# A change to a kernel

A Trainium2 kernel in raw Bass. Each change is traced through the code before it is run; then its result is given, and at the end why.

## The inputs

From the reference program:

~~~python
D_MODEL = 1024
BATCH = 1
SEQ = 256
DEPTH = 2
CHUNK = 64
N_A_LAYERS = DEPTH // 2
N_B_LAYERS = DEPTH - N_A_LAYERS
GMLP_BLOCK = 128
GMLP_WIDTH = D_MODEL
GMLP_GROUPS = 8
GMLP_GROUP_DIM = GMLP_WIDTH // GMLP_GROUPS
N_HEADS = 16
HEAD_DIM = D_MODEL // N_HEADS
LEFT_CHUNKS = 8
BAND = (LEFT_CHUNKS + 1) * CHUNK
PAD = LEFT_CHUNKS * CHUNK
REL_CLIP = 128
REL_SIZE = 2 * REL_CLIP + 1
D_FF = ((8 * D_MODEL // 3 + 127) // 128) * 128
CONV_WIDTH = 3
EPS = 1e-6
NEG_INF = -1e30
PLE_DIM = 256
SB_HEADS = 8
SB_HEAD_DIM = 64
SB_WIDTH = SB_HEADS * SB_HEAD_DIM
RW_HEADS = 8
RW_HEAD_DIM = 64
RW_WIDTH = RW_HEADS * RW_HEAD_DIM
RW_DECAY_LORA = 64
RW_AAA_LORA = 64
RW_GATE_LORA = 160
RW_GN_EPS = 64e-5
RW_IN = 3 * RW_WIDTH + RW_DECAY_LORA + RW_AAA_LORA + RW_GATE_LORA
HYB_IN = 3 * SB_WIDTH + RW_IN
HYB_OUT = SB_WIDTH + RW_WIDTH
MLA_HEADS = 16
MLA_NOPE = 64
MLA_ROPE = 32
MLA_V = 64
MLA_Q_RANK = 384
MLA_KV_RANK = 256
MLA_DOWN = MLA_Q_RANK + MLA_KV_RANK + MLA_ROPE
def setup_inputs(seed=0):
    out = dict(first_inputs(seed))
    for name, value in second_inputs(seed + 1).items():
        if name != "x":
            out[name + "_2"] = value
    return out
def setup_inputs(seed=0):
    import zlib
    import numpy as np
    out = dict(_drawn_inputs(seed))
    spreads = {}
    factors = {'a_v_norm_g': 5.007,
     'a_b_s': 7.592,
     'kv_norm_g': 8.0,
     'b_norm_g': 8.0,
     'f_conv_b': 5.26,
     'ffn_conv_b_2': 8.0,
     'ple_gate_norm_2': 5.866,
     'rw_a0_2': 4.227,
     'rw_k_k_2': 2.999,
     'rw_ln_w_2': 3.168,
     'rw_ln_b_2': 8.0,
     'mla_q_norm_2': 8.0,
     'mla_kv_norm_2': 5.198}
    for name, (base, spread) in spreads.items():
        noise = np.random.default_rng([zlib.crc32(name.encode()), seed]).standard_normal(out[name].shape)
        drawn = base * np.exp(spread * noise) if base else spread * noise
        out[name] = __import__('jax').numpy.asarray(drawn.astype(out[name].dtype))
    for name, factor in factors.items():
        out[name] = (out[name] * factor).astype(out[name].dtype)
    return out
~~~

## The kernel

This version passes the check below. Parts that the changes do not touch are left out, as marked.

~~~python
from contextlib import ExitStack
import numpy as np
import concourse.bass as bass
from concourse import mybir
F32 = mybir.dt.float32
F32R = mybir.dt.float32r
I32 = mybir.dt.int32
ALU = mybir.AluOpType
ACT = mybir.ActivationFunctionType
AX_X = mybir.AxisListType.X
P = 128
T = 256
D = 1024
KD = D // P
# ... lines 15 to 23 left out
HCON = 6 * 128 + 6 * 64
# ... lines 25 to 29 left out
DECAY = -float(np.exp(np.float64(-0.5)))
# ... lines 31 to 52 left out
N_GM, N_FF0, N_AT, N_FF1, N_FIN1, N_HY, N_FF2, N_PL0, N_ML, N_FF3, N_PL1, N_FIN2 = range(12)
EARLY = {N_GM: ("a_norm", 4), N_FF0: ("f_norm0", 2), N_AT: ("kv_norm", 3), N_FF1: ("f_norm1", 2), N_HY: ("at_norm0", 3),
         N_FF2: ("ff_norm0", 2), N_ML: ("at_norm1", 3), N_FF3: ("ff_norm1", 2)}
EARLY_AT = {n: i for i, n in enumerate(EARLY)}
SCALED_AT = {n: sum(c for m, (_, c) in EARLY.items() if m < n) for n in EARLY}
FOLDED = tuple(n for n in range(12) if n not in (N_FIN1, N_FIN2))
ADDED_BY = {n: sum(2 if m in FOLDED else 1 for m in range(n)) for n in range(12)}
# ... lines 60 to 74 left out
        return c - 4
    if c in (C0["hy"] + 9, C0["hy"] + 10):
        return 2 * C0["hy"] + 19 - c
    if C0["ml_d"] <= c < C0["ml_d"] + 3:
        return C0["ml_d"] + (c - C0["ml_d"] + 1) % 3
    if C0["ml_k"] <= c < C0["ml_q"]:
        return c + 3
    if C0["ml_q"] <= c < C0["ml_o"]:
        return c - 3
    return c
# ... lines 85 to 93 stand in the diff
            return ctx.enter_context(nc.semaphore(name))
        def sb(name, shape, dt=F32, where=ctx):
            return where.enter_context(nc.sbuf_tensor(name, shape, dt))
        raw = [sb(f"raw{i}", [P, CHUNK]) for i in range(RING)]
        w_hi = [sb(f"w_hi{i}", [P, CHUNK], F32R) for i in range(RING)]
        w_lo = [sb(f"w_lo{i}", [P, CHUNK], F32R) for i in range(RING)]
        hT = sb("hT", [P, KD, T])
        vec = sb("vec", [P, NV])
        eye_ones = sb("eye_ones", [P, 2 * P])
        rs = sb("rs", [P, T])
# ... lines 104 to 107 left out
        with ExitStack() as ph:
# ... lines 109 to 153 left out
            with ExitStack() as f:
                pl_e = sb("pl_e", [P, KD, T], where=f)
                pl_sq = sb("pl_sq", [P, KD, T], where=f)
# ... lines 157 to 176 left out
        ps = ctx.enter_context(nc.psum_tensor("ps", [P, 8, 512], F32))
        eye, ones = eye_ones[:, 0:P], eye_ones[:, P:2 * P]
        def half(bank, h):
            return ps[:, bank, T * h:T * h + T]
# ... lines 181 to 186 left out
        def rows(tile, k, n, part):
            if isinstance(k, int):
                return tile[:, k:k + n, part, :]
            return tile[:, bass.ds(k, n), part, :]
# ... lines 191 to 232 left out
            sem(n) for n in ("z_made", "log_made", "stick_made", "after_made", "arg_made", "w_made", "w_masked",
                             "sb_mixed", "sb_hi", "sb_lo")]
        (mu_ready, lora_in, w_proj, a_proj, w_arg, w_sig, a_sig, cum_made, decay_made, kk_made, kk_sq, kk_ss, kk_max,
         kk_rn, rk_made, rk_sum, factors, imdt_made, bonus_made) = [sem(n) for n in (
             "mu_ready", "lora_in", "w_proj", "a_proj", "w_arg", "w_sig", "a_sig", "cum_made", "decay_made", "kk_made",
             "kk_sq", "kk_ss", "kk_max", "kk_rn", "rk_made", "rk_sum", "factors", "imdt_made", "bonus_made")]
        mat_done = sem("mat_done")
        mat_act, mat_dve = sem("mat_act"), sem("mat_dve")
        ch_x, ch_xs, ch_u, ch_us, ch_s, ch_st, ch_y = [
            sem(n) for n in ("ch_x", "ch_xs", "ch_u", "ch_us", "ch_s", "ch_st", "ch_y")]
# ... lines 243 to 250 stand in the diff
        up_done, ml_evac, ml_rope, fold_done, kr_copied, k_evac, kv_hi, kv_lo = [
            sem(n) for n in ("up_done", "ml_evac", "ml_rope", "fold_done", "kr_copied", "k_evac", "kv_hi", "kv_lo")]
        stored = sem("stored")
        block = ctx.enter_context(nc.Block())
        def at_least(eng, s, value):
# ... lines 256 to 263 stand in the diff
            i, b = divmod(j - 3, 4)
            return slot[(1, 0, 2)[i]][:, b, :]
        def hy_bank(g):
            return g if g < 4 else g % 2
        def product_bank(i, b):
            return (2 * i + b) % 3 if i < BESIDE else 2 * ((i + 2) % 4) + b
        def early_tile(n):
            return xB if n in (N_FF1, N_HY, N_ML) else xA
        def flat(i):
            return slot[i][:].rearrange("p b t -> p (b t)")
        class Own:
            def __init__(self, eng, s):
                self.eng, self.s, self.n = eng, s, 0
            def mark(self, ins):
                ins.then_inc(self.s, 1)
                self.n += 1
                return self.n
            def wait(self, n=None):
                self.eng.wait_ge(self.s, self.n if n is None else n)
        class Chunk:
            def __init__(self, first, it=None):
                self.first, self.it, self.slot = first, it, first % RING
            def count(self, more):
                return self.first + more if self.it is None else self.it * RING + (self.first + more)
            def landed(self):
                n = 16 * (self.first // RING + 1)
                return n if self.it is None else self.it * 16 + n
            def ahead(self):
                if self.it is None and self.first + AHEAD >= NCH:
                    return None
                return Chunk(self.first + AHEAD, self.it)
# ... lines 295 to 299 left out
        def wait_up(eng, g):
            if g in ends_chunk:
                eng.wait_ge(chunk_used, ends_chunk[g] + 1)
            else:
                eng.wait_ge(up_done, g + 1 - sum(e < g for e in ends_chunk))
# ... lines 305 to 339 left out
        def _(pool):
            def add_squares(n):
                pool.wait_ge(sq_made, 4 * n + 2)
                nc.gpsimd.tensor_tensor(xt[:, 0:2, :], xt[:, 0:2, :], xt[:, 2:4, :], ALU.add).then_inc(sq_added, 1)
                if n in FOLDED:
                    pool.wait_ge(sq_made, 4 * n + 3)
                    pool.wait_ge(sq_added, ADDED_BY[n] + 1)
                    nc.gpsimd.tensor_tensor(xt[:, 0:2, :], xt[:, 0:2, :], xt[:, 4:6, :], ALU.add).then_inc(sq_added, 1)
# ... lines 348 to 353 left out
            add_squares(N_AT)
            pool.wait_ge(h_updated, 8)
            pool.dma_start(at_bias[:], rel).then_inc(bias_landed, 16)
            pool.wait_ge(sq_added, ADDED_BY[N_AT] + 2)
# ... lines 358 to 369 left out
            pool.dma_start(pl_in[:], p_t[0]).then_inc(p_landed, 16)
# ... lines 371 to 377 left out
            pool.dma_start(pl_in[:], p_t[1]).then_inc(p_landed, 16)
# ... lines 379 to 381 left out
        def _(act):
            own = Own(act, act_own)
            def split_hi(c):
                if c is None:
                    return
                act.wait_ge(raw_landed[c.slot], c.landed())
                at_least(act, chunk_used, c.count(1 - RING))
                nc.scalar.activation(w_hi[c.slot][:], raw[c.slot][:], ACT.Copy).then_inc(hi_made, 1)
            def inverse_root(dst, sums, width, made):
                own.mark(nc.scalar.activation(dst, sums, ACT.Ln, bias=col("eps"), scale=1.0 / width))
                own.wait()
                nc.scalar.activation(dst, dst, ACT.Exp, scale=-0.5).then_inc(made, 1)
# ... lines 394 to 413 left out
            def round_unit(o, dst, u):
                lo, hi = UNITS[u]
                act.wait_ge(xt_made, 8 * o + hi)
                nc.scalar.activation(dst[:, lo:hi, 0, :], xt[:, lo:hi, :], ACT.Copy).then_inc(x_hi_made, 1)
            def round_x(o, dst):
                for u in range(len(UNITS)):
                    round_unit(o, dst, u)
# ... lines 421 to 428 left out
            def ffn(f, n):
# ... lines 430 to 482 left out
                if f >= 2:
                    act.wait_ge(p_landed, 16 * (f - 1))
                    nc.scalar.activation(pl_x[:, :, 0, :], pl_in[:], ACT.Copy).then_inc(p_hi, 1)
# ... lines 486 to 530 left out
            own.mark(nc.scalar.activation(gm_x[:], ps[:, 5, 0:2], ACT.Ln, bias=col("eps"), scale=1.0 / D))
            own.wait()
            own.mark(nc.scalar.activation(gm_x[:], gm_x[:], ACT.Exp, scale=-0.5))
# ... lines 534 to 536 left out
            own.wait()
# ... lines 538 to 568 left out
            for b in range(4):
                square(N_AT, b)
            split_hi(Chunk(C0["at_k"]).ahead())
            root_norm(N_AT)
            round_x(OUT_KV, xB)
            early = EARLY[N_AT][1]
            for g in range(1, early):
                split_hi(Chunk(C0["at_k"] + g).ahead())
            def qkv_copy(g):
                act.wait_ge(chunk_used, C0["at_k"] + g + 1)
                two = ps[:, g if g < 4 else g % 2, :].rearrange("p (b t) -> p b t", b=2)
                if g < 4:
                    ins = nc.scalar.activation(at_k[:, 2 * g:2 * g + 2, :], two, ACT.Copy)
                elif g < 8:
                    ins = nc.scalar.activation(at_qT[:, 2 * (g - 4):2 * (g - 4) + 2, :], two, ACT.Copy, scale=0.125)
                else:
                    ins = nc.scalar.activation(at_v[:, :, T * (g - 8):T * (g - 7)], two, ACT.Copy)
                ins.then_inc(qkv_evac, 1)
            for g in range(5):
                if g >= early:
                    split_hi(Chunk(C0["at_k"] + g).ahead())
                else:
                    act.wait_ge(raw_scaled, SCALED_AT[N_AT] + g + 1)
                qkv_copy(g)
                if g == early - 1:
# ... lines 594 to 643 left out
            def log_parts(u):
# ... lines 645 to 648 left out
                own.mark(nc.scalar.activation(buf, z, ACT.Abs))
                own.wait()
                own.mark(nc.scalar.activation(buf, buf, ACT.Exp, scale=-1.0))
                own.wait()
# ... lines 653 to 659 left out
            def decay(dst, i, sign):
                cums = ps[:, 2:6, :].rearrange("p b (t i n) -> p b t i n", t=2, i=2)
                nc.scalar.activation(slot[dst][:].rearrange("p b (t n) -> p b t n", t=2), cums[:, :, :, i, :], ACT.Exp,
# ... lines 663 to 707 left out
            own.mark(nc.scalar.activation(slot[9][:], slot[9][:], ACT.Ln, scale=65536.0))
            own.wait()
# ... lines 710 to 727 left out
            log_parts(1)
            hy_copy(11)
            weights(0)
            split_hi(Chunk(c0 + 11).ahead())
            log_parts(2)
            weights(1)
            hy_copy(12)
            log_parts(3)
            round_sb(0)
            round_sb(1)
# ... lines 738 to 744 stand in the diff
            act.wait_ge(factors, 5)
            copy_product(0, 3)
            weights(2)
            copy_product(1, 5)
            weights(3)
            copy_product(2, 6)
            split_hi(Chunk(c0 + 12).ahead())
            round_sb(2)
# ... lines 753 to 759 stand in the diff
                nc.scalar.activation(slot[12][:, 2 * b:2 * b + 2, :],
                                     ps[:, 4 + b, :].rearrange("p (b t) -> p b t", b=2), ACT.Copy).then_inc(y_made, 1)
            for b in range(2):
                act.wait_ge(yc_made, b + 1)
                nc.scalar.activation(slot[13][:, 2 * b:2 * b + 2, :], slot[12][:, 2 * b:2 * b + 2, :],
                                     ACT.Square).then_inc(y_sq, 1)
            for b in range(2):
                act.wait_ge(y_var, b + 1)
                own.mark(nc.scalar.activation(slot[14][:, 2 * b:2 * b + 2, :],
                                              ps[:, b, :].rearrange("p (b t) -> p b t", b=2), ACT.Ln,
                                              bias=col("gn_eps")))
                own.wait()
# ... lines 772 to 779 left out
            square(N_FF2, 0)
            split_hi(Chunk(co + 2).ahead())
            for b in range(1, 4):
                square(N_FF2, b)
            split_hi(Chunk(co + 3).ahead())
            root_norm(N_FF2)
            round_x(OUT_FF2, xB)
            ffn(2, N_FF2)
            def ple(i):
                n, o = (N_PL0, OUT_PL0) if i == 0 else (N_PL1, OUT_PL1)
# ... lines 790 to 796 stand in the diff
                    else:
# ... lines 798 to 803 stand in the diff
                    c = Chunk(c0 + 1 + g)
                    if g < 3:
                        split_hi(c.ahead())
                    act.wait_ge(chunk_used, c.count(1))
                    if g >= 2:
                        act.wait_ge(h_updated, 4 * (n if i == 0 else n) + g - 1)
                    nc.scalar.activation(pl_sg[g % 2][:], ps[:, GATE_BANK[g], :].rearrange("p (b t) -> p b t", b=2),
                                         ACT.Sigmoid).then_inc(g_on, 1)
                    if g == 3:
                        nc.scalar.preload_act_table_set("natural_log_exp_and_others")
# ... lines 814 to 909 left out
        def _(dve):
            own = Own(dve, dve_own)
            def link(ins):
                own.mark(ins)
                own.wait()
            def split_lo(c):
                if c is None:
# ... lines 917 to 922 left out
            def fold_squares(n):
                dve.wait_ge(sq_made, 4 * n + 4)
                dve.wait_ge(sq_added, ADDED_BY[n] + 2)
                nc.vector.tensor_tensor(xt[:, 6:8, :], xt[:, 6:8, :], xt[:, 0:2, :], ALU.add).then_inc(sq_folded, 1)
            def refine(y, sums, width, tmp):
                link(nc.vector.tensor_tensor(tmp, y, y, ALU.mult))
                link(nc.vector.scalar_tensor_tensor(out=tmp, in0=sums, scalar=EPS * width, in1=tmp, op0=ALU.add, op1=ALU.mult))
                link(nc.vector.tensor_scalar(tmp, tmp, -0.5 / width, 1.5, ALU.mult, ALU.add))
                link(nc.vector.tensor_tensor(y, y, tmp, ALU.mult))
            def rest_x(o, dst, u):
                lo, hi = UNITS[u]
                dve.wait_ge(x_hi_made, 5 * o + u + 1)
                nc.vector.tensor_tensor(dst[:, lo:hi, 1, :], xt[:, lo:hi, :], dst[:, lo:hi, 0, :].bitcast(F32),
                                        ALU.subtract).then_inc(x_lo_made, 1)
            def rope_angles():
# ... lines 938 to 940 left out
                c2 = float(np.float32(np.round((two_pi - c1) * 2 ** 20) / 2 ** 20))
                c3 = float(np.float32(two_pi - c1 - c2))
# ... lines 943 to 945 left out
                link(nc.vector.tensor_scalar(ml_n, ml_ang, 1.0 / two_pi, col("turn"), ALU.mult, ALU.add))
                link(nc.vector.tensor_scalar(ml_n, ml_n, magic, None, ALU.add))
                link(nc.vector.tensor_scalar(ml_n, ml_n, magic, None, ALU.subtract))
                for c in (c1, c2, c3):
                    link(nc.vector.scalar_tensor_tensor(out=ml_ang, in0=ml_n, scalar=-c, in1=ml_ang, op0=ALU.mult, op1=ALU.add))
                link(nc.vector.tensor_scalar(ml_ang, ml_ang, col("phase"), None, ALU.add))
# ... lines 952 to 954 left out
            def scale_x(o, dst, gain):
                for k in range(KD):
                    nc.vector.scalar_tensor_tensor(out=xt[:, k, :], in0=hT[:, k, :], scalar=col(gain, k), in1=rs[:],
                                                   op0=ALU.mult, op1=ALU.mult).then_inc(xt_made, 1)
                    if k in rest_after:
                        rest_x(o, dst, rest_after[k])
                rest_x(o, dst, 4)
# ... lines 962 to 974 left out
            def add_quarter(b, bank):
                nc.vector.tensor_tensor(hT[:, 2 * b:2 * b + 2, :], hT[:, 2 * b:2 * b + 2, :],
                                        ps[:, bank, :].rearrange("p (b t) -> p b t", b=2),
                                        ALU.add).then_inc(h_updated, 1)
# ... lines 979 to 988 left out
            def ffn(f, n):
# ... lines 990 to 994 left out
                def convolve(acc, bank, q, off, nth):
                    for b in range(2):
                        j = q * 2 + b
                        nc.vector.scalar_tensor_tensor(out=acc[:, b, 2:T], in0=half(bank, b)[:, 0:T - 2],
                                                       scalar=dcol(f"cw{f}", j, off), in1=acc[:, b, 2:T],
                                                       op0=ALU.mult, op1=ALU.add).then_inc(tap_done, 1)
                    for b in range(2):
                        j = q * 2 + b
                        dve.wait_ge(tap_done, q * taps + (tap0 + nth + b + 1))
                        last = nc.vector.scalar_tensor_tensor(out=acc[:, b, 1:T], in0=half(bank, b)[:, 0:T - 1],
                                                              scalar=dcol(f"cw{f}", j, off + nblk),
                                                              in1=acc[:, b, 1:T], op0=ALU.mult, op1=ALU.add)
                    return last
                def product(q, par):
                    dve.wait_ge(gate_on, q + (base + 1))
                    if both:
                        dve.wait_ge(up_conv, q + (base + 1))
                        up = up_acc[par][:]
                    else:
                        up = ps[:, 2 * par, :].rearrange("p (b t) -> p b t", b=2)
                        if isinstance(q, int) and q == 0:
                            dve.wait_ge(raw_scaled, SCALED_AT[n] + 1)
                        if not isinstance(q, int) or q >= 2:
                            dve.wait_ge(hid_lo, q + (base - 1))
                    nc.vector.tensor_tensor(up_acc[par][:], up, gate_acc[par][:], ALU.mult).then_inc(prod_made, 1)
# ... lines 1020 to 1023 left out
                def pair(q, par, cu, cg, first=False):
# ... lines 1025 to 1032 left out
                    if not first:
                        product(q - 1, 1 - par)
# ... lines 1035 to 1045 left out
                product(PAIRS - 1, (PAIRS - 1) % 2)
# ... lines 1047 to 1053 left out
                if f >= 2:
                    dve.wait_ge(p_hi, f - 1)
                    nc.vector.tensor_tensor(pl_x[:, :, 1, :], pl_in[:], pl_x[:, :, 0, :].bitcast(F32),
                                            ALU.subtract).then_inc(p_lo, 1)
# ... lines 1058 to 1072 left out
                if n + 1 == N_AT:
                    split_lo(Chunk(C0["at_k"]).ahead())
            def biased_max(a, m, bias, sign):
# ... lines 1076 to 1079 left out
                for i in range(2):
                    for t, (lo, hi) in enumerate(((0, P), (P, 384))):
                        n = 4 * m + 2 * i + t
                        last = nc.vector.tensor_tensor_reduce(pr[:, i, lo:hi], ps[:, 4 + i, lo:hi], bias(i, t), sign, 3e38,
                                                              ALU.add, ALU.min, st[:, 0, n:n + 1])
# ... lines 1085 to 1125 left out
            def v_sums(g):
                dve.wait_ge(gm_evac, g + 3)
                for t in range(2):
                    own.mark(nc.vector.tensor_tensor_reduce(
                        gm_junk[:], vnat[:, t, T * g:T * g + T], vnat[:, t, T * g:T * g + T], 1.0, 0.0, ALU.mult,
                        ALU.add, gm_sum[:, 4 * t + g:4 * t + g + 1]))
                    own.wait()
# ... lines 1133 to 1136 left out
            nc.vector.tensor_reduce(gm_rs[:, 2:4], gm_sum[:].rearrange("p (t g) -> p t g", t=2), AX_X,
                                    ALU.add).then_inc(gm_sums, 1)
# ... lines 1139 to 1141 left out
            for k in range(KD):
# ... lines 1143 to 1151 left out
                link(nc.vector.scalar_tensor_tensor(
                    out=xk, in0=half(4 + k // 2, k % 2).rearrange("p (n i) -> p n i", n=2), scalar=col("a_vnorm", k),
                    in1=bsb[:, k:k + 1, :].broadcast_to([P, 2, P]), op0=ALU.mult, op1=ALU.add))
# ... lines 1155 to 1165 left out
            root(N_AT)
            refine(rs[:], half(4, 0), D, at_pr[0][:, 0, 0:T])
            scale_x(OUT_KV, xB, "kv_norm")
            early = EARLY[N_AT][1]
            def at_max(m):
                biased_max(0, m, lambda i, t: at_bias[:, 2 * m + i, P * (1 - t):T], -1.0)
            scale_early(N_AT, 0, C0["at_k"], 0)
            scale_early(N_AT, 1, C0["at_k"] + 1, 1)
            split_lo(Chunk(C0["at_k"] + 1).ahead())
            scale_early(N_AT, 2, C0["at_k"] + 2, 2)
# ... lines 1176 to 1217 left out
            for k in range(KD):
                ins = nc.vector.scalar_tensor_tensor(out=hT[:, k, :], in0=hT[:, k, :], scalar=col("fin1", k), in1=rs[:],
                                                     op0=ALU.mult, op1=ALU.mult)
                if k % 2:
                    ins.then_inc(h_updated, 1)
            nc.vector.tensor_scalar(om_mu[:], col("rw_mu", 0, 15), -1.0, 1.0, ALU.mult, ALU.add).then_inc(mu_ready, 1)
# ... lines 1224 to 1243 left out
            def add_after(u):
                dve.wait_ge(after_made, u + 1)
                nc.vector.tensor_tensor(sb_ls[u % 2][:], sb_ls[u % 2][:],
                                        ps[:, 4 + 2 * (u % 2):6 + 2 * (u % 2), 0:384], ALU.add).then_inc(arg_made, 1)
# ... lines 1248 to 1254 left out
            def shift(g):
                dve.wait_ge(hy_lin, g + 1)
                for b in range(2 if g < 7 else 1):
                    dst = mixed_block(2 * g + b)
                    last = nc.vector.scalar_tensor_tensor(out=dst[:, 1:T], in0=half(hy_bank(g), b)[:, 0:T - 1],
                                                          scalar=col("rw_mu", 2 * g + b), in1=dst[:, 1:T],
                                                          op0=ALU.mult, op1=ALU.add)
# ... lines 1262 to 1278 left out
            for t in range(2):
                dve.wait_ge(w_proj, t + 1)
                nc.vector.tensor_tensor(flat(3)[:, 512 * t:512 * t + 512], ps[:, 2 + t, :], w0b, ALU.add).then_inc(w_arg, 1)
# ... lines 1282 to 1292 left out
            for b in range(RBLK):
                own.mark(nc.vector.tensor_scalar(slot[9][:, b, :], slot[4][:, b, :], -1.0, col("rw_ka", b),
                                                 ALU.add, ALU.mult))
            own.wait()
            link(nc.vector.scalar_tensor_tensor(out=slot[1][:], in0=slot[9][:], scalar=1.0, in1=slot[1][:],
                                                op0=ALU.add, op1=ALU.mult))
# ... lines 1299 to 1309 left out
            for dst, by in ((8, 5), (4, 6), (1, 6)):
                nc.vector.tensor_tensor(slot[dst][:], slot[dst][:], slot[by][:], ALU.mult).then_inc(factors, 1)
# ... lines 1312 to 1335 left out
            def halves(i, b):
                return ps[:, product_bank(i, b), :].rearrange("p (m s) -> p m s", s=64)
            def part(d, b):
                return slot[d][:, 2 * b:2 * b + 2, :].rearrange("p b (c s) -> p (b c) s", s=64)
            def wide(mask):
                return mask.unsqueeze(1).broadcast_to([P, 8, 64])
            eye64 = hcon[:, HCON - 64:HCON]
            def masked(i, dsts):
                for b in range(2):
# ... lines 1345 to 1360 stand in the diff
            mask_weights(3)
            masked(3, ((7, m_d),))
            rest_sb(2)
            masked(4, ((10, m_dt), (15, m_ot)))
            rest_sb(3)
            masked(5, ((12, m_strict),))
            masked(6, ((13, m_incl),))
            masked(7, ((14, m_incl),))
            wait_mat(dve, 4, 4)
# ... lines 1370 to 1383 stand in the diff
            for c in range(NRCH):
                dve.wait_ge(ch_x, c + 1)
                if c == 0:
                    wait_mat(dve, 20, 2)
                nc.vector.tensor_copy(states[2], small(0)).then_inc(ch_xs, 1)
                dve.wait_ge(ch_u, c + 1)
                nc.vector.tensor_scalar(uall[:, c], small(1), -1.0, None, ALU.mult).then_inc(ch_us, 1)
                if c == NRCH - 1:
                    break
# ... lines 1393 to 1396 left out
                else:
                    link(nc.vector.tensor_tensor(states[c % 2], states[(c - 1) % 2], small(2), ALU.add))
# ... lines 1399 to 1403 left out
            for b in range(2):
                dve.wait_ge(y_rstd, b + 1)
                for k in (2 * b, 2 * b + 1):
                    own.mark(nc.vector.scalar_tensor_tensor(out=slot[15][:, k, :], in0=slot[12][:, k, :],
                                                            scalar=col("rw_lnw", k), in1=slot[14][:, k, :], op0=ALU.mult,
                                                            op1=ALU.mult))
                own.wait()
                for k in (2 * b, 2 * b + 1):
                    own.mark(nc.vector.scalar_tensor_tensor(out=slot[15][:, k, :], in0=slot[15][:, k, :],
                                                            scalar=col("rw_lnb", k), in1=slot[9][:, k, :], op0=ALU.add,
                                                            op1=ALU.add))
                own.wait()
# ... lines 1416 to 1429 left out
                    rest_early(N_FF2, g - 1)
            rest_early(N_FF2, 3)
            fold_squares(N_FF2)
            split_lo(Chunk(co + 3).ahead())
            root(N_FF2)
            scale_x(OUT_FF2, xB, "ff_norm0")
            ffn(2, N_FF2)
            def ple(i):
                n, o = (N_PL0, OUT_PL0) if i == 0 else (N_PL1, OUT_PL1)
# ... lines 1439 to 1444 stand in the diff
                    own.mark(nc.vector.scalar_tensor_tensor(out=pl_e[:, k, :], in0=half(k // 2, k % 2),
                                                            scalar=col(f"pl_norm{i}", k), in1=pl_rb[:], op0=ALU.mult,
                                                            op1=ALU.mult))
                own.wait()
                for g in range(4):
                    c = Chunk(c0 + 1 + g)
                    if g < 2:
                        split_lo(c.ahead())
                    dve.wait_ge(g_on, 4 * i + g + 1)
                    link(nc.vector.tensor_tensor(pl_sg[g % 2][:], pl_sg[g % 2][:], pl_e[:, 2 * g:2 * g + 2, :], ALU.mult))
                    nc.vector.tensor_tensor(hT[:, 2 * g:2 * g + 2, :], hT[:, 2 * g:2 * g + 2, :], pl_sg[g % 2][:],
                                            ALU.add).then_inc(h_updated, 1)
# ... lines 1457 to 1567 left out
        def _(pe):
# ... lines 1569 to 1576 left out
            def plain(out, lhsT, rhs, start=True, stop=True):
                return nc.tensor.matmul(out, lhsT, rhs, start=start, stop=stop, skip_group_check=True)
            def weight(c, i, n=1):
                return w_hi[c.slot][:, P * i:P * (i + n)], w_lo[c.slot][:, P * i:P * (i + n)]
            def keep_clock(n, bank=6):
                for _ in range(n):
                    plain(ps[:, bank, 0:P], ones, ones)
            def sum_quarters(n, quarters, idle=True):
                for b in quarters:
# ... lines 1586 to 1593 left out
                    for k in (2 * b, 2 * b + 1):
                        last = plain(half(4, 0), ones, xt[:, k, :], k == 0, k == KD - 1)
# ... lines 1596 to 1600 left out
            def sum_folded(n):
                pe.wait_ge(sq_folded, FOLD_AT[n] + 1)
                plain(half(4, 0), ones, xt[:, 6, :], True, False)
                plain(half(4, 0), ones, xt[:, 7, :], False, True).then_inc(ss_summed, 1)
            def wide_chunk(c, bank, x, ready=None, between={}, blocks=2):
                if c not in in_halves:
                    pe.wait_ge(lo_made, c.count(1))
                for k in range(KD):
                    if k in between:
                        between[k]()
                    if ready is not None:
                        ready(k, x_hi_made)
                        for part in range(2):
                            for b in range(blocks):
                                plain(half(bank, b), weight(c, 2 * k + b)[part], x[:, k, 0, :],
                                      k == 0 and b == 0 and part == 0, False)
# ... lines 1617 to 1624 left out
            def natural_chunk(c, bank, x, ready=None, between={}):
                pe.wait_ge(lo_made, c.count(1))
                for k in range(KD):
                    if k in between:
                        between[k]()
                    if ready is not None:
# ... lines 1631 to 1641 left out
            def early_ready(n):
                def ready(k, made):
                    if k % 2 == 0:
                        pe.wait_ge(raw_hi if made is x_hi_made else raw_lo, 4 * EARLY_AT[n] + k // 2 + 1)
                return ready
            def early_pair(n, ca, cb, at):
                x, ready = early_tile(n), early_ready(n)
                pe.wait_ge(lo_made, cb.count(1))
                for k in range(KD):
                    if k == at:
                        sum_folded(n)
                    ready(k, x_hi_made)
                    for bank, c in enumerate((ca, cb)):
                        for part in range(2):
                            for b in range(2):
                                plain(half(bank, b), weight(c, 2 * k + b)[part], x[:, k, 0, :],
                                      k == 0 and b == 0 and part == 0, False)
                    ready(k, x_lo_made)
                    for bank, c in enumerate((ca, cb)):
                        for b in range(2):
                            last = plain(half(bank, b), weight(c, 2 * k + b)[0], x[:, k, 1, :], False, k == KD - 1)
                        if k == KD - 1:
                            last.then_inc(chunk_used, 1)
            def ffn(f, n, o, x=xB):
                c0, base, both = C0[f"up{f}"], PAIRS * f, f < 2
                up_used = up_conv if both else prod_made
                def pair(q, par, cu, cg, ready=None):
                    if ready is None:
                        pe.wait_ge(up_used, q + (base - 1))
                    wide_chunk(cu, 2 * par, x, ready)
                    if ready is None:
                        pe.wait_ge(gate_conv, q + (base - 1))
                    wide_chunk(cg, 2 * par + 1, x)
                def down(d, c, start=False, stop=False):
                    pe.wait_ge(lo_made, c.count(1))
                    pe.wait_ge(hid_lo, d + (base + 1))
                    for b in range(KD):
                        for k in range(2):
                            if isinstance(d, int):
                                xh, xl = hid[:, 2 * d + k, 0, :], hid[:, 2 * d + k, 1, :]
                            else:
                                xh, xl = [rows(hid, d * 2 + k, 1, i).rearrange("p a t -> p (a t)") for i in range(2)]
                            last = three(half(4 + b // 2, b % 2), *weight(c, KD * k + b), xh, xl,
                                         start and k == 0 and b % 2 == 0, stop and k == 1)
# ... lines 1686 to 1692 stand in the diff
                    for j in range(2):
                        pair(it * 2 + (3 + j), (3 + j) % 2, Chunk(c0 + 6 + 2 * j, it), Chunk(c0 + 7 + 2 * j, it))
                d0 = C0[f"dn{f}"]
                down(0, Chunk(d0), start=True)
                with pe.Fori(0, 2) as it:
                    for s in range(RING):
                        down(it * RING + (1 + s), Chunk(d0 + 1 + s, it))
                down(9, Chunk(d0 + 9))
                down(10, Chunk(d0 + 10), stop=True)
            def project(name, x, ready):
# ... lines 1703 to 1711 left out
            def x_sums():
                pe.wait_ge(eye_landed, 16)
                sum_folded(N_GM)
                for t in range(2):
                    for k in (6, 7):
                        last = plain(ps[:, 5, t:t + 1], xt[:, k, P * t:P * t + P], ones[:, 0:1], k == 6 and t == 0, k == 7)
# ... lines 1718 to 1759 left out
                if m >= 2:
                    pe.wait_ge(o_lo, KD * a + m - 1)
                pt, outs = turned[a][m % len(turned[a])], [half(6 + m % 2, 0)[64 * i:64 * i + 64] for i in range(2)]
                for i in range(2):
                    plain(outs[i], v[:, 0, P * m + 64 * i:P * m + 64 * i + 64], pt[:, i, 0:T], stop=False)
                for i in range(2):
                    last = plain(outs[i][:, P:T], v[:, 1, P * m + 64 * i:P * m + 64 * i + 64], pt[:, i, T:384], start=False)
                last.then_inc(mixed, 1)
            def mixes(*ms):
                for m in ms:
# ... lines 1770 to 1776 stand in the diff
            wide_chunk(Chunk(c0 + 4), 0, xA, x_ready(OUT_Q))
            pe.wait_ge(qkv_evac, 2)
            wide_chunk(Chunk(c0 + 5), 1, xA, None, {2: lambda: scores(0), 6: lambda: scores(1)})
            pe.wait_ge(qkv_evac, 5)
            wide_chunk(Chunk(c0 + 6), 0, xA, None, {4: lambda: turn(0, 0), 5: lambda: scores(2)})
            pe.wait_ge(qkv_evac, 6)
            wide_chunk(Chunk(c0 + 7), 1, xA, None, {2: lambda: turn(0, 1), 3: lambda: scores(3), 6: lambda: turn(0, 2)})
            pe.wait_ge(qkv_evac, 7)
            natural_chunk(Chunk(c0 + 8), 0, xB, None, {1: lambda: scores(4), 5: lambda: scores(5), 6: lambda: turn(0, 3)})
            pe.wait_ge(qkv_evac, 8)
# ... lines 1787 to 1814 left out
            def stick_after(u):
                pe.wait_ge(log_made, u + 1)
                for i in range(2):
                    bank = 4 + 2 * (u % 2) + i
                    plain(ps[:, bank, 0:384], h_after, sb_l[u % 2][:, i, :], stop=False)
                    last = plain(ps[:, bank, P:T], ones, sb_l[u % 2][:, i, T:384], start=False)
# ... lines 1821 to 1842 left out
            for g in range(14):
# ... lines 1844 to 1849 left out
                if g == 0:
                    early_pair(N_HY, Chunk(c0), Chunk(c0 + 1), 5)
# ... lines 1852 to 1857 left out
                else:
                    wide_chunk(Chunk(c0 + g), hy_bank(g), xA, x_ready(OUT_HY) if g == EARLY[N_HY][1] else None,
                               stick_in.get(g, {}), blocks=1 if g == 7 else 2)
# ... lines 1861 to 1885 left out
            def product(i, lhs, rhs, needs, used=None):
                for b in range(2):
                    for j, n in needs:
                        wait_mat(pe, j, n * (b + 1))
                    if i >= BESIDE + 4:
                        wait_mat(pe, i - 4, EVACS.get(i - 4, 1) * (b + 1))
                    elif i < BESIDE and 2 * i + b >= 3:
                        j, h = divmod(2 * i + b - 3, 2)
                        wait_mat(pe, j, EVACS.get(j, 1) * (h + 1))
                    for p in (2 * b, 2 * b + 1):
                        for c in range(NRCH):
                            at = ((p % 2) * NRCH + c) * RCH
                            for hf in range(2):
                                out = ps[64 * hf:64 * hf + 64, product_bank(i, b), at:at + RCH]
                                right = eye[64 * hf:64 * hf + 64, 64 * hf:64 * hf + 64] if rhs is None else tile(rhs, hf, p, c)
                                last = plain(out, tile(lhs, hf, p, c), right)
                    last.then_inc(mat_done, 1)
            pe.wait_ge(factors, 5)
            pe.wait_ge(hy_evac, 6)
            product(0, 4, None, ())
            stick_after(2)
            product(1, 1, None, ())
            stick_after(3)
            product(2, 2, None, ())
            stick_mix(2)
            product(3, 8, 4, ())
            stick_mix(3)
            product(4, 4, 8, ())
            product(5, 1, 8, ())
            product(6, 4, 0, ())
            product(7, 1, 0, ())
            wait_mat(pe, 4, 4)
# ... lines 1918 to 1936 stand in the diff
            wait_mat(pe, 2, 2)
            def each():
                for p in range(RBLK):
                    for hf in range(2):
                        yield p, slice(64 * hf, 64 * hf + 64), hf
            def state(i, p, s):
                return flat(10)[s, 256 * i + 64 * p:256 * i + 64 * p + 64]
            co = [Chunk(C0["hy_o"] + g) for g in range(4)]
            def out_rows(g, k):
# ... lines 1946 to 1992 left out
                for k in range(4, KD):
                    if g == 0 and k % 2 == 0:
                        pe.wait_ge(ro_lo, k // 2 - 1)
                    last = out_rows(g, k)
                last.then_inc(chunk_used, 1)
            ffn(2, N_FF2, OUT_FF2)
            def ple(i):
                n, o = (N_PL0, OUT_PL0) if i == 0 else (N_PL1, OUT_PL1)
                c = Chunk(C0[f"pl_p{i}"])
# ... lines 2002 to 2008 stand in the diff
                                     k == 0, k == 1)
# ... lines 2010 to 2027 stand in the diff
                pe.wait_ge(c_evac, evacs)
                for k in ks:
                    last = plain(half(4 + j, 0), ones, xt[:, k, :], k == ks[0], k == ks[-1])
                last.then_inc(c_ss, 1)
            c0 = C0["ml_d"]
            early_pair(N_ML, Chunk(c0), Chunk(c0 + 1), 5)
            wide_chunk(Chunk(c0 + 2), 2, early_tile(N_ML), None, {5: lambda: latent_sums(1, 2)})
            for m in range(KD):
                c = Chunk(C0["ml_k"] + m // 4)
# ... lines 2037 to 2175 left out
def _constants():
    i = np.arange(P)
    s = np.arange(64)
    eye, ones = np.eye(P), np.ones((P, P))
    after = (i[:, None] > i[None, :])
# ... lines 2181 to 2189 left out
    hyc = np.concatenate([eye, ones, after, tri, head, head / 64.0, cum, cum_x] + small, 1)
# ... lines 2191 to 2272 left out
~~~

## The check

Each version is built for the chip and then run in the instruction-level simulator with its race detector on. The run must end, and the outputs must be finite and agree with the reference within bounds. A version can fail by a data race, a semaphore race, a deadlock, NaN or inf, wrong values, a read of memory that it has not written, or a refusal by the build. The simulator fills memory that was never written with NaN and refuses most reads of bytes that still belong to an earlier tile.

## Change 1, to the kernel above

~~~diff
--- before.py
+++ after.py
@@ -85,9 +85,10 @@
 LOOPED = ((2, C0["at_q"] // RING), ((C0["at_o"] + RING - 1) // RING, (C0["hy"] + 9) // RING),
           ((C0["hy"] + 10) // RING + 1, C0["ml_d"] // RING),
           ((C0["ml_o"] + RING - 1) // RING, NCH // RING), (NCH, NCH))
-BY_ACT = (0, 1, 2, 9, 11, 12, 13, 15, 17, 19, 20, 21)
+BY_ACT = (0, 1, 2, 8, 9, 11, 13, 12, 14, 15, 16, 17, 19, 20, 21)
 BY_DVE = (3, 4, 5, 6, 7, 8, 10, 14, 16, 18)
-EVACS = {4: 2, 8: 2, 14: 2, 16: 2}
+EVACS = {4: 2}
+MADE_AT = {12: 13, 13: 12}
 def build(nc, stream, x_t, vecs, wst, bsp, rel, hyc, w0, lora, mlc, pos, p_t, out):
     with ExitStack() as ctx:
         def sem(name):
@@ -243,8 +244,8 @@
         y_made, y_mean, yc_made, y_sq, y_var, y_rstd, g_proj, ro_made, ro_hi, ro_lo = [
             sem(n) for n in ("y_made", "y_mean", "yc_made", "y_sq", "y_var", "y_rstd", "g_proj", "ro_made", "ro_hi",
                              "ro_lo")]
-        p_landed, p_hi, p_lo, e_done, e_evac, e_ss, e_rs, g_on = [
-            sem(n) for n in ("p_landed", "p_hi", "p_lo", "e_done", "e_evac", "e_ss", "e_rs", "g_on")]
+        p_landed, p_hi, p_lo, e_done, e_evac, e_folded, e_ss, e_rs, g_on = [
+            sem(n) for n in ("p_landed", "p_hi", "p_lo", "e_done", "e_evac", "e_folded", "e_ss", "e_rs", "g_on")]
         ml_landed, cs_arg, cs_made, c_evac, kr_made, c_ss, c_rs, c_made, c_hi, c_lo = [
             sem(n) for n in ("ml_landed", "cs_arg", "cs_made", "c_evac", "kr_made", "c_ss", "c_rs", "c_made", "c_hi",
                              "c_lo")]
@@ -256,8 +257,9 @@
             if not isinstance(value, int) or value > 0:
                 eng.wait_ge(s, value)
         def wait_mat(eng, i, n):
-            order, s = (BY_ACT, mat_act) if i in BY_ACT else (BY_DVE, mat_dve)
-            eng.wait_ge(s, sum(EVACS.get(j, 1) * 2 for j in order[:order.index(i)]) + n)
+            for order, s in ((BY_ACT, mat_act), (BY_DVE, mat_dve)):
+                if i in order and eng is not (nc.scalar if s is mat_act else nc.vector):
+                    eng.wait_ge(s, sum(EVACS.get(j, 1) * 2 for j in order[:order.index(i)]) + n)
         def mixed_block(j):
             if j < 3:
                 return gl[:, j - 1, :] if j else wlal
@@ -738,7 +740,9 @@
             hy_copy(13)
             def copy_product(i, dst):
                 for b in range(2):
-                    act.wait_ge(mat_done, 2 * i + b + 1)
+                    act.wait_ge(mat_done, 2 * MADE_AT.get(i, i) + b + 1)
+                    if i in BY_DVE:
+                        wait_mat(act, i, b + 1)
                     nc.scalar.activation(slot[dst][:, 2 * b:2 * b + 2, :],
                                          ps[:, product_bank(i, b), :].rearrange("p (b t) -> p b t", b=2),
                                          ACT.Copy).then_inc(mat_act, 1)
@@ -753,7 +757,8 @@
             round_sb(3)
             split_hi(Chunk(c0 + 13).ahead())
             split_hi(Chunk(C0["hy_o"]).ahead())
-            for i, dst in ((9, 4), (11, 10), (12, 1), (13, 2), (15, 10), (17, 2), (19, 10), (20, 7), (21, 1)):
+            for i, dst in ((8, 1), (9, 4), (11, 10), (13, 2), (12, 1), (14, 4), (15, 10), (16, 11), (17, 2), (19, 10),
+                           (20, 7), (21, 1)):
                 copy_product(i, dst)
             act.wait_ge(ch_y, 1)
             for b in range(2):
@@ -790,7 +795,6 @@
                 c0 = C0[f"pl_p{i}"]
                 square_norm(n)
                 round_x(o, xA)
-                split_hi(Chunk(c0).ahead())
                 for b in range(4):
                     if b < 3:
                         act.wait_ge(e_done, 3 * i + b + 1)
@@ -798,6 +802,7 @@
                         act.wait_ge(chunk_used, c0 + 1)
                     nc.scalar.activation(pl_sq[:, 2 * b:2 * b + 2, :], ps[:, b, :].rearrange("p (b t) -> p b t", b=2),
                                          ACT.Square).then_inc(e_evac, 1)
+                split_hi(Chunk(c0).ahead())
                 act.wait_ge(e_ss, i + 1)
                 inverse_root(pl_rb[:], half(5, 1), D, e_rs)
                 for g in range(4):
@@ -1345,16 +1350,11 @@
                     dve.wait_ge(mat_done, 2 * i + b + 1)
                     for dst, mask in dsts:
                         nc.vector.tensor_tensor(part(dst, b), halves(i, b), wide(mask), ALU.mult).then_inc(mat_dve, 1)
-            def with_eye(i, dsts):
+            def with_eye(i, dst, factor):
                 for b in range(2):
                     dve.wait_ge(mat_done, 2 * i + b + 1)
-                    for dst, how in dsts:
-                        if how == 0:
-                            ins = nc.vector.tensor_copy(part(dst, b), halves(i, b))
-                        else:
-                            ins = nc.vector.scalar_tensor_tensor(out=part(dst, b), in0=halves(i, b), scalar=float(how),
-                                                                 in1=wide(eye64), op0=ALU.mult, op1=ALU.add)
-                        ins.then_inc(mat_dve, 1)
+                    nc.vector.scalar_tensor_tensor(out=part(dst, b), in0=halves(i, b), scalar=float(factor),
+                                                   in1=wide(eye64), op0=ALU.mult, op1=ALU.add).then_inc(mat_dve, 1)
             add_after(2)
             mask_weights(2)
             add_after(3)
@@ -1370,14 +1370,14 @@
             for b in range(2):
                 nc.vector.scalar_tensor_tensor(out=part(11, b), in0=part(10, b), scalar=-1.0, in1=wide(eye64),
                                                op0=ALU.mult, op1=ALU.add).then_inc(imdt_made, 1)
-            with_eye(8, ((1, 0), (2, 1)))
+            with_eye(8, 2, 1)
+            with_eye(10, 7, 1)
             split_lo(Chunk(c0 + 12).ahead())
-            with_eye(10, ((7, 1),))
+            with_eye(14, 7, -1)
+            with_eye(16, 15, 1)
+            with_eye(18, 4, 1)
             split_lo(Chunk(c0 + 13).ahead())
             split_lo(Chunk(C0["hy_o"]).ahead())
-            with_eye(14, ((4, 0), (7, -1)))
-            with_eye(16, ((11, 0), (15, 1)))
-            with_eye(18, ((4, 1),))
             states = [flat(10)[:, 256 * i:256 * i + 256].rearrange("p (b i) -> p b i", b=RBLK) for i in range(3)]
             small = lambda bank: ps[:, bank, 0:256].rearrange("p (b i) -> p b i", b=RBLK)
             uall = slot[11][:].rearrange("p c (b i) -> p c b i", b=RBLK)
@@ -1439,6 +1439,15 @@
                 c0 = C0[f"pl_p{i}"]
                 root(n)
                 scale_x(o, xA, f"pl_gnorm{i}")
+                for evacs, to, by in ((2, 0, 2), (4, 4, 6), (4, 4, 0)):
+                    dve.wait_ge(e_evac, 4 * i + evacs)
+                    if by == 0:
+                        own.wait()
+                    added = nc.vector.tensor_tensor(pl_sq[:, to:to + 2, :], pl_sq[:, to:to + 2, :],
+                                                    pl_sq[:, by:by + 2, :], ALU.add)
+                    if by:
+                        own.mark(added)
+                added.then_inc(e_folded, 1)
                 split_lo(Chunk(c0).ahead())
                 dve.wait_ge(e_rs, i + 1)
                 for k in range(KD):
@@ -1686,7 +1695,7 @@
                         if stop and b % 2 and b < KD - 1:
                             last.then_inc(down_bank, 1)
                     last.then_inc(chunk_used, 1)
-                early_pair(n, Chunk(c0), Chunk(c0 + 1), 2)
+                early_pair(n, Chunk(c0), Chunk(c0 + 1), 4)
                 pair(1, 1, Chunk(c0 + 2), Chunk(c0 + 3), x_ready(o))
                 pair(2, 0, Chunk(c0 + 4), Chunk(c0 + 5))
                 with pe.Fori(0, (PAIRS - 3) // 2) as it:
@@ -1770,7 +1779,7 @@
                     pe.wait_ge(qkv_evac, 9 + m // 2)
                     mix(0, m, at_v)
             c0 = C0["at_k"]
-            early_pair(N_AT, Chunk(c0), Chunk(c0 + 1), 3)
+            early_pair(N_AT, Chunk(c0), Chunk(c0 + 1), 5)
             wide_chunk(Chunk(c0 + 2), 2, early_tile(N_AT))
             wide_chunk(Chunk(c0 + 3), 3, xB, x_ready(OUT_KV))
             pe.wait_ge(qkv_evac, 1)
@@ -1918,19 +1927,19 @@
             product(8, 10, 7, ((3, 1), (4, 2)))
             product(9, 7, 10, ((3, 1), (4, 2)))
             wait_mat(pe, 7, 2)
-            product(10, 4, 1, ((8, 2), (9, 1)))
+            product(10, 4, 1, ((8, 1), (9, 1)))
             pe.wait_ge(sb_lo, 4)
             pe.wait_ge(imdt_made, 2)
-            product(11, 2, 11, ((8, 2),))
+            product(11, 2, 11, ((8, 1),))
+            product(13, 10, 7, ((10, 1), (11, 1)))
             product(12, 7, 10, ((10, 1), (11, 1)))
-            product(13, 1, None, ((12, 1),))
             product(14, 15, 2, ((13, 1),))
             product(15, 2, 15, ((13, 1),))
-            product(16, 10, 4, ((14, 2), (15, 1)))
-            product(17, 4, 10, ((14, 2), (15, 1)))
-            product(18, 2, 11, ((16, 2), (17, 1)))
-            product(19, 7, 1, ((14, 2), (12, 1)))
-            product(20, 15, 10, ((16, 2), (19, 1)))
+            product(16, 10, 4, ((14, 1), (15, 1)))
+            product(17, 4, 10, ((14, 1), (15, 1)))
+            product(18, 2, 11, ((16, 1), (17, 1)))
+            product(19, 7, 1, ((14, 1), (12, 1)))
+            product(20, 15, 10, ((16, 1), (19, 1)))
             product(21, 4, 7, ((18, 1), (20, 1)))
             for i in range(18, 22):
                 wait_mat(pe, i, 2)
@@ -2002,7 +2011,7 @@
                 pe.wait_ge(p_lo, i + 1)
                 pe.wait_ge(lo_made, c.count(1))
                 for b in range(KD):
-                    if b == 5:
+                    if b == 4:
                         sum_folded(n)
                     for k in range(2):
                         last = three(half(b // 2, b % 2), *weight(c, KD * k + b), pl_x[:, k, 0, :], pl_x[:, k, 1, :],
@@ -2010,18 +2019,17 @@
                     if b % 2 and b < KD - 1:
                         last.then_inc(e_done, 1)
                 last.then_inc(chunk_used, 1)
+                def e_sums():
+                    pe.wait_ge(e_folded, i + 1)
+                    plain(half(5, 1), ones, pl_sq[:, 4, :], True, False)
+                    plain(half(5, 1), ones, pl_sq[:, 5, :], False, True).then_inc(e_ss, 1)
                 for g in range(4):
                     if g == 3:
                         pe.wait_ge(e_rs, i + 1)
-                    early = {}
+                    early = {3: e_sums} if g == 1 else {}
                     if g == 3 and n + 1 not in EARLY:
                         early = {7: lambda: sum_quarters(n + 1, (0, 1))}
                     wide_chunk(Chunk(C0[f"pl_g{i}"] + g), GATE_BANK[g], xA, x_ready(o) if g == 0 else None, early)
-                    if g == 0:
-                        pe.wait_ge(e_evac, 4 * i + 4)
-                        for k in range(KD):
-                            last = plain(half(5, 1), ones, pl_sq[:, k, :], k == 0, k == KD - 1)
-                        last.then_inc(e_ss, 1)
             ple(0)
             def latent_sums(j, evacs):
                 ks = ((0, 1, 2), (3, 4))[j]
~~~

### Trace

1. The diff, hunk by hunk.
- `BY_ACT` gains 8, 14, 16 and puts 13 before 12; `EVACS = {4: 2}`; new `MADE_AT = {12: 13, 13: 12}`.
- New semaphore `e_folded`.
- `wait_mat` waits on both `mat_act` and `mat_dve`, except the caller's own.
- `copy_product` waits `mat_done` through `MADE_AT`, and on `mat_dve` for products in `BY_DVE`.
- ScalarE copy list gains (8,1), (14,4), (16,11); 13 precedes 12.
- ScalarE `ple`: `split_hi(Chunk(c0).ahead())` moves behind the squares.
- `with_eye` loses its copy; the `split_lo` calls move.
- VectorE `ple`: three adds fold `pl_sq` into blocks 4 and 5, then `e_folded`.
- `early_pair` positions 2 to 4 (ffn), 3 to 5 (N_AT).
- TensorE products: needs 2 to 1; product 13 becomes `(13, 10, 7, ((10, 1), (11, 1)))`, issued before 12.
- `sum_folded(n)` at `b == 4`; `e_sums` into `half(5, 1)` inside gate chunk 1 at k = 3.

2. Counts. `mat_act`: 15 entries, 2 each. Bases: 8→6, 9→8, 11→10, 13→12, 12→14, 14→16, 15→18, 16→20, 17→22, 19→24, 20→26, 21→28. The copy list follows this order. `mat_dve`: 3→0, 4→2 (four increments, two `dsts`), 5→6, 6→8, 7→10, 8→12, 10→14, 14→16, 16→18, 18→20, total 22. `with_eye` gives two increments per product in the order 8, 10, 14, 16, 18, so the bases hold. `mat_done`: TensorE issues 11, 13, 12, 14. Product 13 brings 25 and 26; `MADE_AT[13] = 12` gives 2·12+b+1 = 25, 26. Product 12 brings 27, 28, and 2·13+b+1 matches. VectorE's `with_eye` waits are for 8, 10, 14, 16, 18, whose positions are unmoved.

3. Do ScalarE and VectorE meet in one bank for 8, 14, 16? The Trainium skill, "PSUM — Partial Sum Buffer", states that two engines on one bank and quadrant collide, read against read included. For product 8, b = 0, `wait_mat(act, 8, b + 1)` skips `mat_act` and waits `mat_dve >= 13`, the increment of `with_eye(8, 2, 1)` on that bank. VectorE is then on bank b = 1, a different one. The skip rests on `eng is not nc.scalar`; the old `wait_mat(dve, 4, 4)` now depends on the same identity test. Should `act` not be `nc.scalar`, ScalarE would wait `mat_act >= 7` before producing it. The printed lines do not settle that identity.

4. Bank reuse after the swap. `BESIDE` is left out; for i ≥ `BESIDE` the bank pair is `2 * ((i + 2) % 4) + b`, which depends on i alone. Product 13 uses banks 6, 7 after product 9 and waits `wait_mat(pe, 9, b + 1)`; product 12 uses 4, 5 after product 8 and now waits both `mat_act >= 7 + b` and `mat_dve >= 13 + b`. Products 16 and 17 wait on 12 and 13 through the table bases. Every bank is released by both of its readers.

5. Values of product 13. Before, product 12 was slot7ᵀ·slot10 into slot 1, and product 13 multiplied slot 1 as `lhs` by the identity, giving (slot7ᵀ·slot10)ᵀ = slot10ᵀ·slot7. Now `product(13, 10, 7)` computes slot10ᵀ·slot7 directly, with needs on 10 (writer of slot 7) and 11 (writer of slot 10). Same matrix, into slot 2.

6. Slot overwrites against earlier readers.
- Slot 1 by copy 8: readers are products 5 and 7, earlier on TensorE than the `mat_done` of 8. The Trainium skill, "TensorE: Matmul & The Clock Gate", states that matmuls finish in program order. Copy 12 overwrites slot 1 after `mat_done` 27, past product 10.
- Slot 2 by copy 13 at `mat_done` 25: its reader, product 11, ended at 24. Its previous writer `with_eye(8, 2, 1)` was awaited by product 11.
- Slot 7 by `with_eye(14, 7, -1)` at `mat_done` 29: products 13 and 12 are done.
- Slot 10 by copy 15 at 31: likewise past both readers.
- Slot 4 by copy 14; then `with_eye(18, 4, 1)` at 37, after products 16 and 17, which awaited copy 14.
- Slot 11 by copy 16 at 33: product 11 read it long before. `uall` overwrites it after `ch_u`, which TensorE raises after `wait_mat(pe, i, 2)` for 18 to 21.
- Product 19 reads slot 1 under `(12, 1)`: `mat_act >= 15 + b`.

7. Do the moved `split_lo` calls block? `split_lo(c0 + 12)` stands after `with_eye(10)` and needs `split_hi(c0 + 12)`, which ScalarE issues before its copy list. `split_lo(c0 + 13)` and `hy_o` follow `with_eye(18)`; their `split_hi` also precede the list, as `split_hi(Chunk(C0["hy_o"]).ahead())` shows. The chunks these prepare are `AHEAD` further on, and no `product` waits on `lo_made`. The body of `stick_mix` is left out. No cycle shows.

8. The fold. Trip (2,0,2): waits `e_evac >= 4i+2`, blocks 0:2 += 2:4, marked. Trip (4,4,6): waits `4i+4`, blocks 4:6 += 6:8, marked. Trip (4,4,0): `own.wait()` covers both marks, blocks 4:6 += 0:2, and `added.then_inc(e_folded, 1)` is its only increment, since `if by:` is false. Block 4 holds 0+2+4+6 and block 5 holds 1+3+5+7, so `e_sums` gives the same total. All operands are SBUF fp32 from partition 0. For i = 1 the squares rewrite `pl_sq` after ScalarE passed `e_ss >= 1`, which follows `e_folded`.

9. Can `ple` deadlock? VectorE: `scale_x`, fold, `split_lo(Chunk(c0).ahead())`, `e_rs`. The squares need `e_done` and `chunk_used >= c0 + 1`, from the `pl_p` chunk, whose `lo_made` was produced earlier. ScalarE reaches them after `round_x(o, xA)`, which needs only `xt_made` from `scale_x`. TensorE runs gate chunk 0 and starts chunk 1 before `e_sums`; these need `lo_made` for c0+1 and c0+2, while the delayed split makes c0+`AHEAD`. `AHEAD` is left out, but the printed sequence `split_hi(Chunk(co + 2).ahead())` and the delayed `split_lo(Chunk(co + 3).ahead())` does not fix it. Even with `AHEAD` = 2, the split of c0+2 follows the fold, which needs nothing from chunk 1, so it arrives. ScalarE at `e_ss` has already issued that `split_hi`. `split_lo(Chunk(c0 + 1).ahead())` comes after `e_rs` as before and prepares c0+1+`AHEAD`, later than chunk 1.

10. Does `e_sums` disturb PSUM? Its first matmul has `start=True` on bank 5 and clears that bank's written-bits while chunk 1's group is open in `GATE_BANK[1]`. `GATE_BANK` is left out. Printed lines bound it: `pe.wait_ge(e_rs, i + 1)` stands only before g = 3, and `half(5, 1)` had to survive chunks 1 and 2 until ScalarE read it, and was written while chunk 0's result stood unread. Banks 0 to 3 hold the `pl_p` result until VectorE reads it after `e_rs`. The sigmoid reads a whole gate bank, so chunks 0 and 1 lie outside bank 5. `inverse_root` reads bank 5 while TensorE writes a different bank, and the sigmoid reads follow on ScalarE as before.

11. Moved `sum_folded`. In `early_pair` it comes later and writes bank 4 while the pair accumulates in banks 0 and 1; the `ready` waits for k = 2 (ffn) and for k = 4 (N_AT) now precede it and rest on `raw_hi`, `raw_lo`. VectorE's `rest_early(N_FF2, 3)` precedes `fold_squares(N_FF2)`, so these do not need the sum; N_HY and N_ML use 5. In `ple` it comes one block earlier and keeps its wait on `sq_folded`, which needs nothing from the `pl_p` chunk.

12. Weighing. No certain fault was found. The riskiest new access is ScalarE's read of the banks of products 8, 14, 16 beside VectorE's, closed by `wait_mat(act, i, b + 1)`. What remains open is the identity test in step 3, where a deadlock would follow, and one more semaphore allocation. The forecast is a pass.

Verdict before the run: it passes the check (chance of passing: 77 in 100).

### Result

The version passed the check.

## Why change 1 passed

A near version failed with a data race:

~~~text
PsumBankConflict: PSUM bank conflict (core 0): Activation READ(ps) and the earlier DVE READ(ps) both use PSUM bank 4, partitions 0-31, and nothing orders them: the earlier instruction is DVE instruction #715 and engine Activation is only synchronized with DVE instructions through #709.
[cut]
~~~

From that version to this one:

~~~diff
--- before.py
+++ after.py
@@ -259,5 +259,5 @@
         def wait_mat(eng, i, n):
             for order, s in ((BY_ACT, mat_act), (BY_DVE, mat_dve)):
-                if i in order:
+                if i in order and eng is not (nc.scalar if s is mat_act else nc.vector):
                     eng.wait_ge(s, sum(EVACS.get(j, 1) * 2 for j in order[:order.index(i)]) + n)
         def mixed_block(j):
@@ -742,4 +742,6 @@
                 for b in range(2):
                     act.wait_ge(mat_done, 2 * MADE_AT.get(i, i) + b + 1)
+                    if i in BY_DVE:
+                        wait_mat(act, i, b + 1)
                     nc.scalar.activation(slot[dst][:, 2 * b:2 * b + 2, :],
                                          ps[:, product_bank(i, b), :].rearrange("p (b t) -> p b t", b=2),
~~~

Products 8, 14 and 16 used to be read from PSUM by VectorE alone, both copies made in `with_eye`. The change moves the plain copy to ScalarE, so two engines read one bank, both released by the same `mat_done` value. The Trainium skill, "PSUM — Partial Sum Buffer", states that two engines on one bank and quadrant collide even when both only read, and the message applies the same rule.

`wait_mat(act, i, b + 1)` under `if i in BY_DVE` keeps them apart. For product 8, b = 0, ScalarE waits for `mat_dve >= 13`, the increment of `with_eye(8, 2, 1)` on that bank. The added test `eng is not (nc.scalar if s is mat_act else nc.vector)` makes that call usable: product 8 is also in `BY_ACT`, so without the test ScalarE would wait for `mat_act >= 7`, its own coming increment (not run).

The near version lacks the wait, and its message names an Activation read and a DVE read of bank 4 with nothing ordering them. The pair is likely `copy_product(8, 1)` and `with_eye(8, 2, 1)` at b = 0: `2 * ((i + 2) % 4) + b` gives 4 for product 8, the first shared product. Product 16 also maps to bank 4; product 14 maps to banks 0 and 1.

On a chip. No chip run of this version is shown, and a pass in the simulator leaves that open.

The trace in hindsight. Step 3 decided it, naming the shared read and its closing line. Step 6 is false in "readers are products 5 and 7": `product(1, 1, None, ())` also reads slot 1, earlier still, so the conclusion holds. The pass settles that `act` is `nc.scalar`. Step 3 left `wait_mat(dve, 4, 4)` unfollowed: it likely emits no wait now, and slot 10's write is ordered before its read through TensorE, since product 6 comes after a `wait_mat(pe, 4, 4)` and `masked(6)` waits for product 6's `mat_done`. Steps 4, 7, 9 and 10 rested on left-out `BESIDE`, `AHEAD`, `stick_mix` and `GATE_BANK`; the simulator met no deadlock or wrong sum there.

To carry over. When a PSUM evacuation is split between ScalarE and VectorE, check that one reader is ordered behind the other, as by a wait on its increment, for each bank and quadrant that both read, since waiting on the same matmul semaphore does not order them. When a wait helper learns to skip the caller's own semaphore, recheck its older same-engine callers.
